# A change to a kernel

A Trainium2 kernel in Tile. Each change is traced through the code before it is run; then its result is given, and at the end why.

## The inputs

From the reference program:

~~~python
D_MODEL = 1024
BATCH = 1
SEQ = 1024
DEPTH = 2
SB_HEADS = 8
SB_HEAD_DIM = 64
SB_WIDTH = SB_HEADS * SB_HEAD_DIM
RET_HEADS = 4
RET_HEAD_DIM = 128
RET_WIDTH = RET_HEADS * RET_HEAD_DIM
EVEN_IN = 3 * SB_WIDTH + 4 * RET_WIDTH
GLA_HEADS = 4
GLA_DK = 128
GLA_DV = 256
GLA_K_WIDTH = GLA_HEADS * GLA_DK
GLA_V_WIDTH = GLA_HEADS * GLA_DV
GLA_GATE_RANK = 16
GLA_GATE_TAU = 16.0
ODD_IN = 2 * GLA_K_WIDTH + 2 * GLA_V_WIDTH + GLA_GATE_RANK
D_FF = 2816
CONV_WIDTH = 3
Q_BLOCK = 128
RET_CHUNK = 128
GLA_CHUNK = 64
ROPE_BASE = 10000.0
EPS = 1e-6
N_EVEN = (DEPTH + 1) // 2
N_ODD = DEPTH // 2
kernel_name = "hybrid_stickbreak_retention_gla_convffn"
_drawn_inputs = setup_inputs
def setup_inputs(seed: int = 0) -> dict:
    key = jax.random.key(seed)
    ks = jax.random.split(key, 20)
    f32 = jnp.float32
    def nrm(k, shape, scale):
        return jax.random.normal(k, shape, f32) * scale
    return {
        'x': nrm(ks[0], (BATCH, SEQ, D_MODEL), 1.0),
        'mix_norm_g': 1.0 + nrm(ks[1], (DEPTH, D_MODEL), 0.02),
        'even_w_in': nrm(ks[2], (N_EVEN, D_MODEL, EVEN_IN), D_MODEL ** -0.5),
        'sb_q_gain': 1.0 + nrm(ks[3], (N_EVEN, SB_HEAD_DIM), 0.02),
        'sb_k_gain': 1.0 + nrm(ks[4], (N_EVEN, SB_HEAD_DIM), 0.02),
        'ret_out_gain': 1.0 + nrm(ks[5], (N_EVEN, RET_HEAD_DIM), 0.02),
        'even_w_out': nrm(ks[6], (N_EVEN, SB_WIDTH + RET_WIDTH, D_MODEL), (SB_WIDTH + RET_WIDTH) ** -0.5),
        'odd_w_in': nrm(ks[7], (N_ODD, D_MODEL, ODD_IN), D_MODEL ** -0.5),
        'gla_w_alpha': nrm(ks[8], (N_ODD, GLA_GATE_RANK, GLA_K_WIDTH), GLA_GATE_RANK ** -0.5),
        'gla_b_alpha': nrm(ks[9], (N_ODD, GLA_K_WIDTH), 0.1),
        'gla_out_gain': 1.0 + nrm(ks[10], (N_ODD, GLA_DV), 0.02),
        'odd_w_out': nrm(ks[11], (N_ODD, GLA_V_WIDTH, D_MODEL), GLA_V_WIDTH ** -0.5),
        'ffn_norm_g': 1.0 + nrm(ks[12], (DEPTH, D_MODEL), 0.02),
        'ffn_w_up': nrm(ks[13], (DEPTH, D_MODEL, 2 * D_FF), D_MODEL ** -0.5),
        'ffn_conv_w': nrm(ks[14], (DEPTH, CONV_WIDTH, D_FF), CONV_WIDTH ** -0.5),
        'ffn_conv_b': nrm(ks[15], (DEPTH, D_FF), 0.01),
        'ffn_w_down': nrm(ks[16], (DEPTH, D_FF, D_MODEL), D_FF ** -0.5),
    }
def setup_inputs(seed=0):
    import zlib
    import numpy as np
    out = dict(_drawn_inputs(seed))
    spreads = {}
    factors = {'sb_q_gain': 8.0,
     'sb_k_gain': 8.0,
     'ret_out_gain': 4.598,
     'gla_b_alpha': 2.909,
     'gla_out_gain': 6.198,
     'ffn_norm_g': 2.784,
     'ffn_conv_b': 7.837}
    for name, (base, spread) in spreads.items():
        noise = np.random.default_rng([zlib.crc32(name.encode()), seed]).standard_normal(out[name].shape)
        drawn = base * np.exp(spread * noise) if base else spread * noise
        out[name] = __import__('jax').numpy.asarray(drawn.astype(out[name].dtype))
    for name, factor in factors.items():
        out[name] = (out[name] * factor).astype(out[name].dtype)
    return out
~~~

## The kernel

This version passes the check below. Parts that the changes do not touch are left out, as marked.

~~~python
import collections
import contextlib
import functools
import itertools
import numpy as np
import concourse.bass as bass
import concourse.tile as tile
from concourse import mybir
F32 = mybir.dt.float32
F32R = mybir.dt.float32r
BF16 = mybir.dt.bfloat16
AF = mybir.ActivationFunctionType
ALU = mybir.AluOpType
PSUM = bass.MemoryType.PSUM
P = 128
T = 1024
D = 1024
NC = 8
NF = 22
EPS = 1e-6
HALVES = (slice(0, 512), slice(512, 1024))
class Trunk:
# ... lines 23 to 27 left out
    def op(self, p):
        return [self.big[p >= 12].tile([P, 512], F32R, tag=f"s{p}{t}", name="op", bufs=1) for t in "hl"]
    def pj(self, name, tag="pj"):
        return self.psum.tile([P, 512], F32, tag=tag, name=name, bufs=2)
    def stat(self, name, tag="st"):
        return self.psum.tile([P, 512], F32, tag=tag, name=name, bufs=1)
# ... lines 34 to 47 left out
        hi = self.wp.tile([P, 512], F32R, tag="wh", name="wh", bufs=6)[:, :n]
        self.last_hi = nc.scalar.copy(hi, x).ins
        lo = self.wp.tile([P, 512], F32R, tag="wl", name="wl", bufs=6)[:, :n]
# ... lines 51 to 54 left out
    def unit(self, ps, ops, half, c, last=NC - 1):
# ... lines 56 to 58 left out
        hi, lo = ops[c // per]
# ... lines 60 to 63 left out
    def begin(self, gen):
        if gen is not None:
            wait = next(gen, None)
            if wait is not None:
# ... lines 68 to 83 left out
        for (srcs, body), after in zip(units, [u[0] for u in units[1:]] + [then]):
# ... lines 85 to 116 left out
        hi, lo = ws[c // 2]
# ... lines 118 to 145 left out
        nc.vector.tensor_tensor(lo, x, hi.bitcast(F32), op=ALU.subtract)
        ps = self.stat(name)
        nc.tensor.matmul(ps, self.ones_r, hi, start=True, stop=False)
        nc.tensor.matmul(ps, self.ones_r, lo, start=False, stop=True)
# ... lines 150 to 152 left out
        nc.scalar.activation(out, mean, AF.Ln, scale=k, bias=self.eps)
# ... lines 154 to 156 left out
        nc.vector.scalar_tensor_tensor(out if res is None else res, tmp, 1.5, out, op0=ALU.add, op1=ALU.mult)
    def norm_begin(self, pool, bufs=1, tags=("ssum0", "ssum1", "nsq")):
# ... lines 159 to 164 left out
        add = (nc.gpsimd if add_on_pool else nc.vector).tensor_tensor
# ... lines 166 to 183 left out
        hi, lo = [self.xs.tile([P, T], F32R, tag="xs", name=n, bufs=16) for n in ("xhi", "xlo")]
# ... lines 185 to 189 left out
    def norm_end(self, tok, second="O", parts=None):
        nc = self.nc
        self.rstd = self.cp.tile([P, T], F32, tag="rstd", name="rstd", bufs=1)
# ... lines 193 to 215 left out
    def out_left(self, wsrc, d, get, engine, early, third=False):
# ... lines 217 to 224 left out
        def add(o, a, b, op=ALU.subtract):
            nc.gpsimd.tensor_tensor(raw[o], raw[a], raw[b], op=op)
        def sums():
            load("21")
            load("22")
            raw["s2"] = get("s2")
            add("21", "11", "21")
            add("s2", "22", "21")
        load("11")
        if early:
            sums()
# ... lines 236 to 242 left out
        if not early:
            sums()
        if third:
# ... lines 246 to 253 left out
        if not third:
            add("12", "12", "s2")
            yield operand("12")
    def out_lefts(self, wsrc, ds, n, engine=None, early=False, third=False):
        def get(i):
            def f(k):
                if i == 0 and k != "s2" and engine is None and not early:
# ... lines 261 to 264 left out
        ops = [self.out_left(wsrc, d, get(i), engine, early, third) for i, d in enumerate(ds)]
        made = [[], []]
        for _ in range(n):
            for i in range(2):
                made[i].append(next(ops[i]))
        return [itertools.chain(m, o) for m, o in zip(made, ops)]
    def out_sum(self, cat, k, c, engine):
        i, j = c, c + 4
        t1, t2 = HALVES
        x, y, w, z = cat[i][:, t1], cat[i][:, t2], cat[j][:, t1], cat[j][:, t2]
# ... lines 275 to 278 left out
        engine.tensor_tensor(o, a, b, op=ALU.subtract)
    def out_hi(self, cat, k, c):
        i, j = c, c + 4
        b = cat[i if k in (1, 5, 7) else j][:, HALVES[k in (3, 5, 6)]]
        if k not in self.right[c]:
            self.right[c][k] = self.op(self.slot[c, k])
        return self.nc.scalar.copy(self.right[c][k][0], b).ins
    def out_lo(self, cat, k, c, engine):
        i, j = c, c + 4
        b = cat[i if k in (1, 5, 7) else j][:, HALVES[k in (3, 5, 6)]]
        hi, lo = self.right[c][k]
        return engine.tensor_tensor(lo, b, hi.bitcast(F32), op=ALU.subtract).ins
    def out_split(self, cat, k, c, engine):
        return self.out_hi(cat, k, c), self.out_lo(cat, k, c, engine)
# ... lines 293 to 298 left out
    def out_first(self, cat, res, norm, mm, gate):
        nc, tc = self.nc, self.tc
        self.xs.release()
        self.big = [None, tc.alloc_tile_pool(name="big1", bufs=1, side="right", reuse_waits="tile")]
        self.right = [{} for _ in range(4)]
        self.slot = {(c, k): o + c for k, o in ((7, 0), (5, 4), (4, 8), (1, 12), (2, 16), (3, 20), (6, 24))
                     for c in range(4)}
        for k in (1, 2, 3, 6):
            for c in range(4):
                self.right[c][k] = self.op(self.slot[c, k])
# ... lines 309 to 318 stand in the diff
            for _ in mm:
                pass
            for c in range(4):
                H(1, c)
            next(norm)
            for c in range(4):
                L(1, c, g)
            for c in range(3):
# ... lines 327 to 358 stand in the diff
        banks = {}
        begin = {}
        def product(bank, k):
            lefts = [next(o) for o in ops]
# ... lines 363 to 372 stand in the diff
            else:
                order = [(p, c, m) for some in ((cs[:3], cs[3:]) if k == 2 else (cs,))
                         for m in range(3) for c in some for p in range(2)]
            for p, c, m in order:
                left, right = lefts[p][m == 2], self.right[c][k][m == 1]
                nc.tensor.matmul(banks[bank, p], left[:, c * P:(c + 1) * P], right,
                                 start=(start and c == cs[0] and m == 0), stop=(c == cs[-1] and m == 2),
                                 skip_group_check=True)
        def sums(block, bank, end):
            for p, d in enumerate(ds):
                d, s = d + (4 if block[0] == "2" else 0), HALVES[block[1] == "2"]
                if (block, p) not in begin:
                    begin[block, p] = h[d][:, s] if not part else \
                        self.rr.tile([P, 512], F32, tag="rr", name="rr", bufs=8)
                    nc.sync.dma_start(begin[block, p], res[d][:, s])
                x = begin[block, p]
                i = nc.vector.tensor_tensor(h[d][:, s] if end else x, banks[bank, p], x, op=ALU.add)
                self.last_sum = i.ins
        product("x", 1)
        yield
        if third:
# ... lines 394 to 399 stand in the diff
            yield
            product("x", 6)
            yield
# ... lines 403 to 408 stand in the diff
            product("x", 5)
            sums("22", "x", True)
            sums("12", "x", True)
            product("z", 4)
            sums("21", "z", True)
            return
        sums("11", "x", False)
        yield
        product("y", 2)
        if not part:
            sums("11", "y", True)
        product("x", 6)
        sums("21", "x", False)
        yield
        product("z", 7)
        sums("22", "z", False)
        if part:
            sums("11", "y", True)
        yield
        product("x", 5)
        sums("22", "x", True)
        product("z", 4)
        sums("21", "z", True)
        product("x", 3)
        sums("12", "x", True)
    def sb_qk(self, pool, begin=None):
        nc = self.nc
        q, k = [[self.lp.tile([P, T], F32R, tag="L", name="qk", bufs=10) for _ in range(n)] for n in (2, 3)]
        rows = slice(0, 64), slice(64, 128)
        es = [None] * 4
        def split(st, s, ts, key):
            gain = self.cols[:, key:key + 1]
            for hd in range(2):
                own = rows[hd]
                nc.scalar.activation(ts[hd][own, s], st[own], AF.Copy, scale=gain[own])
            for hd in range(2):
                own, other = rows[hd], rows[1 - hd]
                t = ts[hd][own, s]
                low = ts[2][own, s] if key else ts[hd][other, s]
                nc.vector.scalar_tensor_tensor(low, st[own], gain[own], t.bitcast(F32), op0=ALU.mult, op1=ALU.subtract)
            if key:
                for hd in range(2):
                    nc.gpsimd.tensor_copy(ts[hd][rows[1 - hd], s], ts[hd][rows[hd], s])
        def evac(tp, ps):
            if begin and tp > 1:
                e = [begin() for _ in range(2)]
            else:
                e = [pool.tile([P, 512], F32, tag=t, name=t, bufs=2) for t in ("e0", "e1")]
            es[tp] = e[0]
            rt = self.rstd_tok[:, 2 * tp:2 * tp + 2]
            for j in range(2):
                js = slice(j * 256, (j + 1) * 256)
                nc.scalar.activation(e[1][:, js], ps[:, js], AF.Square, scale=rt[:, j:j + 1])
# ... lines 462 to 481 left out
            s = HALVES[tp // 2]
            yield 2
            for i, ts in enumerate((q, k)):
                st = self.stat("st")
                for j in range(4):
                    o = j % 2 * 256 + i * P
                    nc.tensor.transpose(st[:, j * P:(j + 1) * P], es[tp - 1 + j // 2][:, o:o + P], self.ident)
                split(st, s, ts, i)
                yield 3
        return q, k, evac
    def sb_attend(self, q, k, v, vc, cat, pool):
# ... lines 493 to 508 left out
        def weights(z, hd, b, e, end):
            n = e - b
            r = pool.tile([P, 513], F32, tag="r", name="r", bufs=3)
            rest = r[:, :n]
# ... lines 513 to 515 left out
            if e == end:
                first = 1.0
            else:
                first = r[:, n:n + 1]
# ... lines 520 to 528 left out
            tp = self.psum.tile([P, 512], F32, tag="T", name="T", bufs=2)
# ... lines 530 to 538 left out
                ob[0] = self.psum.tile([P, 512], F32, tag="O", name="O", bufs=1)
# ... lines 540 to 571 left out
        rot = self.lp.tile([P, T], F32, tag="L", name="rot", bufs=10)
        def evac(half, ps):
            s = HALVES[half]
            t = pool.tile([P, 512], F32, tag="e0", name="e0", bufs=2)
# ... lines 576 to 581 left out
    def ret_attend(self, h, q, k, v, vc, cat, pool, com):
# ... lines 583 to 586 left out
        kz = self.lp.tile([P, T], F32, tag="L", name="kz", bufs=10)
        for s in HALVES:
            tp = self.psum.tile([P, 512], F32, tag="T", name="kzT", bufs=2)
# ... lines 590 to 592 left out
            nc.scalar.activation(kz[:, s], tp, AF.Copy, scale=zeta)
            yield 1
        state = None
        for half, s in enumerate(HALVES):
            sc = self.psum.tile([P, 512], F32, tag="T", name="sc", bufs=2)
# ... lines 598 to 600 left out
            st = pool.tile([P, 512], F32, tag="st", name="st", bufs=2)
            nc.vector.scalar_tensor_tensor(
                st.rearrange("p (a b) -> p a b", b=P), sc.rearrange("p (a b) -> p a b", b=P), dcol,
                self.causal.unsqueeze(1).broadcast_to([P, 4, P]), op0=ALU.mult, op1=ALU.mult)
            yield 1
            ob = self.psum.tile([P, 512], F32, tag="O", name="ro", bufs=1)
            for j in range(4):
                n = half * 4 + j
# ... lines 609 to 611 left out
                nc.tensor.matmul(ob[:, js], vn, st[:, js], start=True, stop=(n == 0))
# ... lines 613 to 624 left out
            if half == 1:
                self.flush()
            if h == 3 and half == 1:
                sq, o = ob, com.tile([P, 512], F32, tag="e1", name="e1", bufs=2)
                nc.scalar.activation(o, ob, AF.Copy, scale=self.cols[:, 2:3])
                nc.scalar.activation(sq, ob, AF.Square)
            else:
                sq, o = [pool.tile([P, 512], F32, tag=t, name=t, bufs=1) for t in ("e3", "e5")]
                nc.scalar.activation(sq, ob, AF.Square)
                nc.scalar.activation(o, ob, AF.Copy, scale=self.cols[:, 2:3])
            def norm(s=s, sq=sq, o=o, last=(h == 3 and half == 1)):
                hi = com.tile([P, 512], F32R, tag="e0", name="e4h", bufs=2) if last else \
                    pool.tile([P, 512], F32R, tag="e4", name="e4h", bufs=1)
                lo = pool.tile([P, 512], F32R, tag="e2", name="e6", bufs=1)
                nc.scalar.copy(hi, sq)
                nc.vector.tensor_tensor(lo, sq, hi.bitcast(F32), op=ALU.subtract)
                yield 2
                ps = self.stat("rs", "O" if last else "st")
# ... lines 643 to 653 left out
                nc.scalar.activation(e, e, AF.Exp, scale=-0.5)
# ... lines 655 to 664 left out
            if h == 3 and half == 1:
# ... lines 666 to 668 left out
    def gate_products(self):
        ps = [self.pj("pj") for _ in range(2)]
        ops, parts = self.ahead
        for _ in parts:
            pass
        def mms():
            for c in (0, *range(NC - 1, 0, -1)):
                for half in range(2):
                    self.unit(ps[half], ops, half, c, last=1)
                    self.tick()
                yield True
        return ps, mms()
# ... lines 681 to 696 stand in the diff
        self.zeros = pool.tile([P, 1], F32, name="zeros")
        self.ident_bf = pool.tile([P, P], BF16, name="ident_bf")
        self.mneg = pool.tile([P, P], BF16, name="mneg")
        neg = self.wp.tile([P, 512], F32, tag="wr", name="neg", bufs=6)[:, :P]
        nc.sync.dma_start(neg, a["con"][:, 2 * P:])
        nc.vector.tensor_copy(self.ident_bf, self.ident)
        nc.vector.tensor_copy(self.mneg, neg)
        nc.vector.memset(self.zeros, 0.0)
        self.zeros = self.zeros.broadcast_to([P, 512])
    def even_mixer(self, pss, res):
        nc, tc, a = self.nc, self.tc, self.a
        self.pending, self.ahead, self.split_engine = [], None, None
        cat = [self.ap.tile([P, T], F32, tag="ac", name="cat", bufs=8) for _ in range(NC)]
        def values(com, u, tags=()):
            v = com.tile([P, NC, 256], F32, tag="v", name="v", bufs=2)
            def evac(tp, ps):
                for tb in (2 * tp, 2 * tp + 1):
                    nc.scalar.activation(v[:, tb, :], ps[:, tb % 2 * 256:(tb % 2 + 1) * 256], AF.Copy,
                                         scale=self.rstd_tok[:, tb:tb + 1])
            return v, self.project_tok([a["we_v"][u, 0], a["we_v"][u, 1]], evac, tags)
        with tc.tile_pool(name="lp", bufs=1, reuse_waits="tile") as self.lp, \
                tc.tile_pool(name="com", bufs=1, reuse_waits="tile") as com:
            self.mixer_constants(com)
            with tc.tile_pool(name="sb", bufs=1, reuse_waits="tile") as pool:
# ... lines 721 to 731 left out
                def raw_gate(h):
                    def evac(half, ps):
                        c = cat[4 + h][:, HALVES[half]]
                        nc.vector.tensor_tensor(c, ps, self.rstd[:, HALVES[half]], op=ALU.mult)
                        t = com.tile([P, 512], F32, tag="e1", name="sg", bufs=2)
                        self.gate_sig = nc.scalar.activation(t, c, AF.Sigmoid).ins
# ... lines 738 to 745 left out
                for _ in self.work([work], [a["we_t"][8]]):
                    pass
# ... lines 748 to 752 left out
                nc.gpsimd.tensor_tensor(self.cos, self.cos, self.rstd, op=ALU.mult)
                nc.gpsimd.tensor_tensor(self.sin, self.sin, self.rstd, op=ALU.mult)
                for p in range(4):
# ... lines 756 to 770 left out
                    with tc.manual_schedule(engines=self.MANUAL):
                        self.weave(attend, (work, (80, 48, 80, 64)[p]), 72 * P + 24 * self.PAUSE)
                        for _ in work:
                            pass
                v = v[2]
            with tc.tile_pool(name="ret", bufs=1, reuse_waits="tile") as pool:
# ... lines 777 to 800 left out
                group = self.gate(cat, res, com, ps, mm)
# ... lines 802 to 814 left out
        hi, lo = self.right[c][k] = self.op(self.slot[c, k])
        nc.scalar.activation(hi, x, AF.Copy, scale=g)
        nc.vector.scalar_tensor_tensor(lo, x, g, hi.bitcast(F32), op0=ALU.mult, op1=ALU.subtract)
    def gla_split(self, k, c, x, engine):
        nc = self.nc
        hi, lo = self.right[c][k] = self.op(self.slot[c, k])
        i = nc.scalar.copy(hi, x)
        engine.tensor_tensor(lo, x, hi.bitcast(F32), op=ALU.subtract)
        return i.ins
    def gla_mixed(self, c, h):
        t1, t2 = HALVES
        def split(k, x):
            hi, lo = self.right[c][k] = self.op(self.slot[c, k])
            i = self.nc.scalar.copy(hi, x).ins
            self.nc.vector.tensor_tensor(lo, x, hi.bitcast(F32), op=ALU.subtract)
            if k == 6:
                self.t2_hi = i
# ... lines 832 to 840 left out
    def project_pair(self, u, v, fin, pool, s2, ahead=False):
# ... lines 842 to 845 left out
        banks = {}
        def product(bank, k):
            hi, lo = next(ops)
            start = bank not in banks
            if start:
                banks[bank] = self.psum.tile([P, 512], F32, tag="T" if bank == "z" else "pj", name="pp", bufs=2)
            ps = banks[bank]
            for c in range(4):
                bh, bl = self.right[c][k]
                w = slice(c * P, (c + 1) * P)
                nc.tensor.matmul(ps, hi[:, w], bh, start=(start and c == 0), stop=False, skip_group_check=True)
                nc.tensor.matmul(ps, hi[:, w], bl, start=False, stop=False, skip_group_check=True)
                nc.tensor.matmul(ps, lo[:, w], bh, start=False, stop=(c == 3), skip_group_check=True)
            return ps
        def add(x, y, o=None):
# ... lines 861 to 892 left out
    def gla_values(self, s, ops, vt, tags=("pj", "z", "T")):
        nc = self.nc
        banks = {}
        def product(bank, k):
            hi, lo = next(ops)
            start = bank not in banks
            if start:
                tag = tags["xyz".index(bank)]
                banks[bank] = [self.psum.tile([P, 512], F32, tag=tag, name="pv", bufs=2) for _ in range(2)]
            for i in range(4):
                ps = banks[bank][i // 2][:, (i % 2) * 256:(i % 2 + 1) * 256]
                t = slice(i * P, (i + 1) * P)
                for j in range(2):
                    bh, bl = self.right[2 * s + j][k]
                    w = slice(j * 256, (j + 1) * 256)
                    nc.tensor.matmul(ps, bh[:, t], hi[:, w], start=(start and j == 0 and i % 2 == 0), stop=False,
                                     skip_group_check=True)
                    nc.tensor.matmul(ps, bl[:, t], hi[:, w], start=False, stop=False, skip_group_check=True)
                    nc.tensor.matmul(ps, bh[:, t], lo[:, w], start=False, stop=(j == 1), skip_group_check=True)
        def out(bank, t, cols, first=False):
# ... lines 913 to 965 left out
        nc.scalar.activation(ek, ek, AF.Exp, scale=1.0 / 16)
# ... lines 967 to 976 left out
        for _ in self.project_pair(self.a["wod_t"][h], self.a["wod_t"][4 + h], fin, pool, s2):
# ... lines 978 to 995 left out
    def gla_attend(self, h, q, k, v, fac, pool):
# ... lines 997 to 999 left out
        cat = [self.ap.tile([P, T], F32, tag="ac", name="go", bufs=8) for _ in range(2)]
# ... lines 1001 to 1007 left out
        for half, s in enumerate(HALVES):
            sc = self.psum.tile([P, 512], F32, tag="T", name="gsc", bufs=2)
# ... lines 1010 to 1012 left out
            st = pool.tile([P, 512], F32, tag="st", name="gst", bufs=2)
# ... lines 1014 to 1028 left out
                    cb = self.psum.tile([P, 512], F32, tag="O", name="gcb", bufs=1)[:, :256]
# ... lines 1030 to 1039 left out
            sq = self.psum.tile([P, 512], F32, tag="T", name="sq", bufs=2)
# ... lines 1041 to 1054 left out
    def odd_mixer(self, start, dec, outs, res):
# ... lines 1056 to 1092 left out
        for _ in itertools.chain(*mixed[:2]):
            pass
        for _ in itertools.islice(works[0], 2):
            pass
        for _ in itertools.chain(*mixed[2:]):
            pass
        for _ in works[0]:
            pass
        t2_hi = self.t2_hi
        for i, (x, half) in enumerate(self.late):
            with self.tc.issue_after(t2_hi) if i > 1 else contextlib.nullcontext():
                self.square_sum(x, halves=(half,))
# ... lines 1105 to 1116 left out
        nc.scalar.copy(self.walpha, raw)
        nc.gpsimd.tensor_tensor(self.walpha[64:], raw[64:], self.walpha[64:].bitcast(F32), op=ALU.subtract)
# ... lines 1119 to 1123 left out
        nc.vector.tensor_tensor(self.rstd2, self.rstd, self.rstd, op=ALU.mult)
# ... lines 1125 to 1131 left out
        def step(n):
            for _ in itertools.islice(work, n):
                pass
# ... lines 1135 to 1146 left out
        for h in range(4):
# ... lines 1148 to 1152 left out
            if h == 2:
                v.append(self.vp.tile([P, NC, 512], F32, tag="v", name="gv", bufs=1))
                for s in range(2):
                    for _ in self.gla_values(s, self.value_operands(1, s), v[1]):
                        pass
            o = self.gla_attend(h, *e[h], v[h // 2], fac[h], p2)
            gates = self.gla_gates(h, o, p1, s2(), None if h < 3 else later)
            if h < 3:
                for _ in gates:
                    pass
# ... lines 1163 to 1166 left out
        self.lg = pool("lg", "right")
        self.rr = pool("rr", "right")
        cat = []
# ... lines 1170 to 1174 left out
        free = [self.slot[c, k] for k in self.ORDER for c in range(4)]
        old, self.slot = self.right, dict(zip(
# ... lines 1177 to 1179 left out
        new = [{} for _ in range(4)]
        hi, lo = functools.partial(self.out_hi, cat), functools.partial(self.out_lo, cat)
        def split(k, c):
            hi(k, c)
            lo(k, c, nc.gpsimd)
        def product():
            self.right = old
            next(gates)
            self.right = new
        def end():
            x, t = later.pop(0)
# ... lines 1191 to 1199 stand in the diff
        def pull(i):
            while True:
                yield made[i].popleft() if made[i] else next(lefts[i])
        def left():
# ... lines 1204 to 1261 stand in the diff
        p1.release()
        return
    def sums_psum(self, x, g, banks, split):
        nc = self.nc
# ... lines 1266 to 1273 stand in the diff
        yield split(7, b)
        v(b, x[3], gb, a, op0=ALU.mult, op1=ALU.subtract)
        v(a, x[2], gb, a, op0=ALU.mult, op1=ALU.subtract)
        split(5, b)
        yield split(4, a)
    def ffn_direct(self, c, k, h, gi):
        nc = self.nc
        d, s = {1: (c, HALVES[0]), 2: (c + 4, HALVES[0]), 3: (c + 4, HALVES[1])}[k]
        g = self.gains[:, gi * NC + d:gi * NC + d + 1]
        hi, lo = self.right[c][k] = self.op(self.slot[c, k])
        nc.scalar.activation(hi, h[d][:, s], AF.Copy, scale=g)
        nc.vector.scalar_tensor_tensor(lo, h[d][:, s], g, hi.bitcast(F32), op0=ALU.mult, op1=ALU.subtract)
    def ffn_mixed(self, cs, h, gi, banks):
        nc = self.nc
        t1, t2 = HALVES
        def split(c, k, x):
            hi, lo = self.right[c][k] = self.op(self.slot[c, k])
            i = nc.scalar.copy(hi, x)
            j = nc.vector.tensor_tensor(lo, x, hi.bitcast(F32), op=ALU.subtract)
            return i.ins, j.ins
        sums = []
        for c in cs:
            d = gi * NC + c
            g = self.gains[:, d:d + 1], self.gneg[:, 4 * gi - 4 + c:4 * gi - 3 + c], self.gains[:, d + 4:d + 5]
            x = h[c][:, t1], h[c][:, t2], h[c + 4][:, t1], h[c + 4][:, t2]
            sums.append(self.sums_psum(x, g, banks(c), functools.partial(split, c)))
        for _ in range(3):
            last = [next(x) for x in sums][-1]
        return last
# ... lines 1303 to 1313 left out
    def up_operands(self, raw, s2):
# ... lines 1315 to 1318 left out
        g(a21, a11, a21, op=ALU.subtract)
        g(s2, a22, a21, op=ALU.subtract)
# ... lines 1321 to 1325 left out
        g(a12, a12, s2, op=ALU.subtract)
        yield self.operand(a12)
    def put(self, j, k, x):
        nc = self.nc
        t = self.ap.tile([P, T], F32R, tag="ac", name="put", bufs=8)
        hi, lo = t[:, :512], t[:, 512:]
        nc.scalar.copy(hi, x)
        nc.vector.tensor_tensor(lo, x, hi.bitcast(F32), op=ALU.subtract)
        nc.sync.dma_start(self.bsp[j // 2][k], t.bitcast(F32))
    def ffn_up(self, layer, j, pools, first=None, mid=None, squares=None, stats=None):
        nc = self.nc
        cw = self.conv[:, j * 4:j * 4 + 4]
        t1, t2 = HALVES
# ... lines 1339 to 1341 left out
        if first is None:
            s2 = pool.tile([P, 512], F32, tag="s2", name="s2", bufs=1)
            ops = self.up_operands(self.up_weights(layer, j), s2)
        else:
            ops = first
        banks = {}
        lefts = {}
        def product(bank, k, cs=range(4)):
            if k not in lefts:
                lefts[k] = next(ops)
            hi, lo = lefts[k]
            start = bank not in banks
            if start:
                banks[bank] = self.pj("up", ("z", "T")[self.nup % 2])
                self.nup += 1
            ps = banks[bank]
            for c in cs:
                bh, bl = self.right[c][k]
                w = slice(c * P, (c + 1) * P)
                nc.tensor.matmul(ps, hi[:, w], bh, start=(start and c == 0), stop=False, skip_group_check=True)
                nc.tensor.matmul(ps, hi[:, w], bl, start=False, stop=False, skip_group_check=True)
                nc.tensor.matmul(ps, lo[:, w], bh, start=False, stop=(c == 3), skip_group_check=True)
            return ps
# ... lines 1365 to 1368 left out
        if first is not None:
# ... lines 1370 to 1382 left out
        def gate(s, x):
            o = s.start
            us = u[:, 2 + o:514 + o]
            if first is not None and o:
                nc.scalar.copy(us, x)
                x = us
            ev(us, x, self.rstd[:, s], ALU.mult)
            c = self.pj("uc")
            nc.scalar.activation(c, u[:, o:o + 512], AF.Identity, scale=cw[:, 0:1], bias=cw[:, 3:4])
            nc.vector.scalar_tensor_tensor(c, u[:, o + 1:o + 513], cw[:, 1:2], c, op0=ALU.mult, op1=ALU.add)
            nc.vector.scalar_tensor_tensor(c, u[:, o + 2:o + 514], cw[:, 2:3], c, op0=ALU.mult, op1=ALU.add)
            self.silu(c)
            g = pools[1].tile([P, 512], F32, tag="g", name="g", bufs=2)
            ev(g, c, self.rstd[:, s], ALU.mult)
            return g
# ... lines 1398 to 1439 left out
    def load_a(self, g, k, m):
# ... lines 1441 to 1448 left out
        self.nc.sync.dma_start(t, src[:, HALVES[k in ("21", "22")]])
# ... lines 1450 to 1454 left out
        hi, lo = self.dops[g, m, str(k)] = self.op(self.dslot[m, k])
        self.nc.sync.dma_start(hi.bitcast(F32), t[:, :512])
        self.nc.sync.dma_start(lo.bitcast(F32), t[:, 512:])
    def mix_a(self, g, k, m):
        tt = self.nc.gpsimd.tensor_tensor
        a11, a21, a22 = [self.da[g, m, i] for i in ("11", "21", "22")]
        if k == 1:
            tt(a21, a11, a21, op=ALU.subtract)
        else:
            s2 = self.da[g, m, "s2"] = self.da.get((g, m, "s2")) or self.stage_a(g, m, "s2")
            tt(s2, a22, a21, op=ALU.subtract)
    def prep_a(self, g, k, m):
# ... lines 1467 to 1472 left out
        elif k == 3:
            tt(a12, a12, s2, op=ALU.subtract)
# ... lines 1475 to 1479 left out
    def ffn_down(self, h, after, before_last):
        nc = self.nc
        steps = [(g, k) for g in range(len(self.GROUPS)) for k in self.ORDER]
        sets = [("z", "z", "T", "T"), ("pj", "pj", "O", "st")]
        banks = {}
        t1, t2 = HALVES
        target = {1: (0, t1), 2: (0, t1), 6: (4, t1), 7: (4, t2), 5: (4, t2), 4: (4, t1), 3: (0, t2)}
        def multiply(g, k, m, n):
            start, end = m == 0 and k in (1, 2, 7), m == self.GROUPS[g] - 1
            bank = {1: "x", 6: "x", 5: "x", 3: "x", 2: "y", 7: "z", 4: "z"}[k]
            if start:
                tag = sets[(g + (k == 1)) % 2][n]
                banks[bank, n] = self.psum.tile([P, 512], F32, tag=tag, name="dn",
                                                bufs=2 if tag in ("z", "T", "pj") else 1)
            ps = banks[bank, n]
# ... lines 1495 to 1520 left out
    def layer(self, cat, group, wout, res, gi, layer, after, final, bsp, hsp):
# ... lines 1522 to 1528 left out
        if not final:
            self.big[0] = pool("big0", "right")
            for k in (7, 5, 4):
                for c in range(4):
                    self.right[c][k] = self.op(self.slot[c, k])
            h += [self.ap.tile([P, T], F32, tag="ac", name="h", bufs=8) for d in range(NC)]
            lefts, made = list(self.lefts), [collections.deque(), collections.deque()]
            def pull(i):
                while True:
                    yield made[i].popleft() if made[i] else next(lefts[i])
            def make():
                for i in range(2):
# ... lines 1541 to 1576 stand in the diff
                    pass
        begin = self.last_sum
        for _ in self.out_group((2, 3), self.out_lefts(wout, (2, 3), 0, nc.vector), h, res, False):
            pass
        self.rr.release()
        free = [self.slot[c, k] for k in self.ORDER for c in range(4)]
        self.slot = dict(zip([(c, k) for c in range(2) for k in (1, 2, 3, 6, 7, 5, 4)] +
                             [(c, k) for k in (1, 3, 2, 6, 7, 5, 4) for c in (2, 3)], free))
        self.right = [{} for _ in range(4)]
        wk = [pool("wk0"), pool("wk1")]
        s2 = wk[0].tile([P, 512], F32, tag="s2", name="s2", bufs=1)
        ops = self.up_operands(self.up_weights(layer, 0), s2)
        ops = itertools.chain([next(ops) for _ in range(4)], ops)
        self.norm_begin(self.lg, 3, ("glo", "glo", "glo"))
        self.ntmp = [wk[1].tile([P, 512], F32, tag="g", name="nsq", bufs=2) for _ in HALVES] + \
            [self.lg.tile([P, 512], F32, tag="glo", name="nsq", bufs=3)]
        def banks(c):
            if c < 3:
                return self.stat("mx", "O"), self.stat("mx", "st")
            return self.pj("mx"), self.pj("mx")
        for c in range(2):
            with tc.issue_after(begin):
# ... lines 1599 to 1602 left out
                self.ffn_mixed((c,), h, gi, banks)
# ... lines 1604 to 1606 left out
        def squares():
            for i in range(2):
                ps = self.pj("sq")
                nc.scalar.activation(ps, h[2][:, HALVES[i]], AF.Square)
# ... lines 1611 to 1614 left out
        memory = [(wk[1], "b11"), (wk[1], "t1"), (wk[1], "d"), (wk[0], "p")]
# ... lines 1616 to 1618 left out
        first = [ops, lambda: self.ffn_mixed((2, 3), h, gi, banks), squares,
                 lambda: self.norm_end(False, "pj", parts)]
# ... lines 1621 to 1625 left out
        for j in range(NF):
            self.ffn_up(layer, j, wk, *(first if j == 0 else ()))
# ... lines 1628 to 1635 left out
        self.dslot = self.slot
        left = [pool("sa0"), pool("sa1")]
        names = [f"{n}{m}" for m in range(3) for n in ("a21", "a22", "s2")]
        tags = [(self.slot[3, k] >= 12, f"s{self.slot[3, k]}{t}") for k in self.ORDER for t in "hl"]
# ... lines 1640 to 1667 left out
        def before_last():
            if not final:
                with tc.issue_after(self.last_hi):
                    nc.scalar.preload_act_table_set("natural_log_exp_and_others")
                free = [self.slot[c, k] for c in (2, 3) for k in self.ORDER] + \
# ... lines 1673 to 1697 left out
    def run(self):
        nc, tc, a = self.nc, self.tc, self.a
        with tc.tile_pool(name="cp", bufs=1) as self.cp, \
# ... lines 1701 to 1703 left out
            self.psum = tc.alloc_tile_pool(name="psm", bufs=1, space=PSUM)
            self.xs = tc.alloc_tile_pool(name="xs", bufs=1, side="right", reuse_waits="tile")
# ... lines 1706 to 1714 left out
            ps = self.psum.tile([P, 512], F32, tag="T", name="warm", bufs=2)
# ... lines 1716 to 1759 left out
            res = [a["xT"][c] for c in range(NC)]
            cat, group = self.even_mixer(pss, res)
# ... lines 1762 to 1848 left out
~~~

## The check

Each version is built for the chip and then run in the instruction-level simulator with its race detector on. The run must end, and the outputs must be finite and agree with the reference within bounds. A version can fail by a data race, a semaphore race, a deadlock, NaN or inf, wrong values, a read of memory that it has not written, or a refusal by the build. The simulator fills memory that was never written with NaN and refuses most reads of bytes that still belong to an earlier tile. Tile gives a tile its slot at its first write; tiles of one tag take their slots in the order in which the code first writes them, while other ready work may be reordered; a deadlock over slots is found when the kernel is built.

## Change 1, to the kernel above

~~~diff
--- before.py
+++ after.py
@@ -309,10 +309,10 @@
         v, g = nc.vector, nc.gpsimd
         sp = functools.partial(self.out_split, cat)
         self.h = []
-        group = self.out_group((0, 1), self.lefts, self.h, res, True, third="wz")
+        group = self.out_group((0, 1), self.lefts, self.h, res, True, third=True)
         H = functools.partial(self.out_hi, cat)
         L = functools.partial(self.out_lo, cat)
-        self.sums = [None] * 4
+        self.sums, self.last = [None] * 4, [None] * 2
         with tc.manual_schedule(engines=self.MANUAL):
             next(norm)
             next(norm)
@@ -327,32 +327,57 @@
                 H(2, c)
             for _ in norm:
                 pass
+            for c in range(3):
+                H(3, c)
             self.sums[0] = self.out_sums(cat, 0, [self.stat("mx", "O"), self.stat("mx", "st")])
-            next(self.sums[0])
             gate(0, 0)
-            self.last_silu = gate(1, 0)
+            gate(1, 0)
             for c in range(3):
                 L(2, c, g)
             next(group)
-            next(self.sums[0])
-            gate(0, 1)
-            H(2, 3)
-            L(2, 3, v)
-            gate(1, 1)
+            first, _, low, _ = self.sums[0]
+            first(6)
+            low(6)
+            for half, k in ((0, 2), (1, 3)):
+                x = gate(half, 1)
+                hi, _ = self.right[3][k]
+                nc.scalar.copy(hi, x)
+                if half == 0:
+                    for c in range(3):
+                        L(3, c, g)
+                self.last[half] = x
+            for half, k in ((0, 2), (1, 3)):
+                hi, lo = self.right[3][k]
+                v.tensor_tensor(lo, self.last[half], hi.bitcast(F32), op=ALU.subtract)
+                nc.scalar.copy(cat[7][:, HALVES[half]], self.last[half])
             next(group)
         return group
     def out_sums(self, cat, c, banks):
         t1, t2 = HALVES
         x, y = cat[c], cat[c + 4]
-        def split(k, x):
-            if k not in self.right[c]:
-                self.right[c][k] = self.op(self.slot[c, k])
-            hi, lo = self.right[c][k]
-            self.nc.scalar.copy(hi, x)
-            self.nc.vector.tensor_tensor(lo, x, hi.bitcast(F32), op=ALU.subtract)
-        self.nc.scalar.activation(banks[0], x[:, t2], AF.Copy, scale=-1.0)
-        yield
-        yield from self.sums_psum((x[:, t1], x[:, t2], y[:, t1], y[:, t2]), (1.0, None, 1.0), banks, split)
+        b11, b12, b21, b22 = x[:, t1], x[:, t2], y[:, t1], y[:, t2]
+        a, b = banks
+        v, copy = self.nc.vector, self.nc.scalar.copy
+        bank = {6: a, 7: b, 5: b, 4: a}
+        copy(a, b12)
+        def low(*ks):
+            for k in ks:
+                hi, lo = self.right[c][k]
+                v.tensor_tensor(lo, bank[k], hi.bitcast(F32), op=ALU.subtract)
+        def high(*ks):
+            for k in ks:
+                if k not in self.right[c]:
+                    self.right[c][k] = self.op(self.slot[c, k])
+                copy(self.right[c][k][0], bank[k])
+        def first(*ks):
+            v.tensor_tensor(b, b22, a, op=ALU.subtract)
+            v.tensor_tensor(a, b11, b, op=ALU.add)
+            high(*(ks or (6, 7)))
+        def second():
+            v.tensor_tensor(b, b22, a, op=ALU.subtract)
+            v.tensor_tensor(a, b21, a, op=ALU.subtract)
+            high(5, 4)
+        return first, second, low, high
     def out_group(self, ds, ops, h, res, part, cs=range(4), third=False):
         nc = self.nc
         t1, t2 = HALVES
@@ -363,10 +388,10 @@
             start = (bank, 0) not in banks
             if start:
                 for p in range(2):
-                    if third and bank in third:
+                    if third and bank == "z":
                         banks[bank, p] = self.stat("out", ("O", "st")[p])
                     else:
-                        banks[bank, p] = self.pj("out", {"x": "z", "y": "T", "z": "T" if third else "pj"}[bank])
+                        banks[bank, p] = self.pj("out", {"x": "z", "y": "T", "z": "pj", "w": "pj"}[bank])
             if not third or k not in (1, 2, 3):
                 order = [(p, c, m) for c in cs for p in range(2) for m in range(3)] if third and k == 6 else \
                     [(p, c, m) for p in range(2) for c in cs for m in range(3)]
@@ -394,6 +419,7 @@
             product("y", 2)
             yield
             product("w", 3)
+            yield
             sums("11", "x", False)
             yield
             sums("11", "y", True)
@@ -403,6 +429,7 @@
             sums("12", "w", False)
             yield
             product("z", 7)
+            yield
             sums("21", "x", False)
             sums("22", "z", False)
             yield
@@ -681,16 +708,15 @@
     def gate(self, cat, res, pool, ps, mm):
         nc, norm = self.nc, self.last_norm
         self.lefts = self.out_lefts(self.a["wo_e"], (0, 1), 2, third=True)
-        u = [None, None]
         def evac(half, step):
             s = HALVES[half]
+            x = ps[half]
             if step == 0:
-                t = pool.tile([P, 512], F32, tag="e0", name="e0", bufs=2)
-                nc.vector.tensor_tensor(t, ps[half], self.rstd[:, s], op=ALU.mult)
-                u[half] = t
-                return nc.scalar.activation(t, t, AF.Silu).ins
+                nc.vector.tensor_tensor(x, x, self.rstd[:, s], op=ALU.mult)
+                nc.scalar.activation(x, x, AF.Silu)
             else:
-                return nc.vector.tensor_tensor(cat[7][:, s], cat[7][:, s], u[half], op=ALU.mult).ins
+                nc.vector.tensor_tensor(x, x, cat[7][:, s], op=ALU.mult)
+            return x
         return self.out_first(cat, res, norm, mm, evac)
     def mixer_constants(self, pool):
         nc, a = self.nc, self.a
@@ -1191,9 +1217,6 @@
             nc.vector.tensor_tensor(x, x, t, op=ALU.mult)
         def chain(c, banks=None):
             return self.out_sums(cat, c, banks or [self.stat("mx", "O"), self.stat("mx", "st")])
-        def rest(x):
-            for _ in x:
-                pass
         product()
         lefts = self.out_lefts(a["wo_o"], (0, 1), 0, third=True)
         made = [collections.deque(), collections.deque()]
@@ -1204,58 +1227,65 @@
             for i in range(2):
                 made[i].append(next(lefts[i]))
         self.h = []
-        group = self.out_group((0, 1), [pull(i) for i in range(2)], self.h, res, True, (0, 1, 3, 2), "w")
+        group = self.out_group((0, 1), [pull(i) for i in range(2)], self.h, res, True, (0, 1, 3, 2), True)
         with tc.manual_schedule(engines={mybir.EngineType.DVE, mybir.EngineType.Activation}):
             product()
             product()
             c0 = chain(0)
-            next(c0)
             product()
             for c in range(4):
                 hi(1, c)
-            next(c0)
+            c0[0]()
             for c in range(4):
                 lo(1, c, nc.gpsimd)
             left()
             product()
-            next(c0)
+            c0[2](6)
             product()
+            c0[2](7)
+            c0[1]()
             end()
             split(2, 0)
             split(2, 1)
             product()
             end()
             left()
-            rest(c0)
+            c0[2](5, 4)
             end()
             split(2, 3)
             end()
             split(2, 2)
             next(group)
             c1 = chain(1)
-            next(c1)
-            next(c1)
-            for c in (0, 1, 3, 2):
-                split(3, c)
+            c1[0]()
+            split(3, 0)
+            split(3, 1)
+            c1[2](6, 7)
+            c1[1]()
             left()
-            next(c1)
+            c1[2](5, 4)
+            split(3, 3)
+            split(3, 2)
             next(group)
-            rest(c1)
-            c3, c2 = chain(3), chain(2, [self.pj("mx") for _ in range(2)])
-            for x in (c3, c2):
-                next(x)
-                next(x)
-            next(c3)
-            rest(c3)
+            c3 = chain(3)
+            c3[0]()
             self.h += [self.ap.tile([P, T], F32, tag="ac", name="h", bufs=8) for d in range(NC)]
             next(group)
+            c3[2](6, 7)
+            next(group)
+            next(group)
+            c2 = chain(2, [self.pj("mx", "T") for _ in range(2)])
+            c2[0]()
             left()
+            c3[1]()
+            c2[2](6)
             next(group)
-            next(c2)
+            c3[2](5, 4)
+            c2[2](7)
             next(group)
-            rest(c2)
+            c2[1]()
             left()
-            next(group)
+            c2[2](5, 4)
             next(group)
             for _ in group:
                 pass
@@ -1266,8 +1296,7 @@
         v = nc.vector.scalar_tensor_tensor
         a, b = banks
         ga, gn, gb = g
-        if gn is not None:
-            nc.scalar.activation(a, x[1], AF.Copy, scale=gn)
+        nc.scalar.activation(a, x[1], AF.Copy, scale=gn)
         v(b, x[3], gb, a, op0=ALU.mult, op1=ALU.add)
         v(a, x[0], ga, b, op0=ALU.mult, op1=ALU.add)
         yield split(6, a)
@@ -1541,36 +1570,38 @@
                     made[i].append(next(lefts[i]))
             self.lefts[:] = [pull(i) for i in range(2)]
             s = self.sums
+            _, second, low, high = s[0]
             with tc.manual_schedule(engines={mybir.EngineType.DVE, mybir.EngineType.Activation}):
-                for c in range(3):
-                    self.out_hi(cat, 3, c)
-                    self.out_lo(cat, 3, c, nc.gpsimd)
+                high(7)
                 make()
-                self.out_hi(cat, 3, 3)
-                self.out_lo(cat, 3, 3, nc.vector)
-                for _ in s[0]:
-                    pass
-                s[1] = self.out_sums(cat, 1, [self.pj("mx") for _ in range(2)])
-                next(s[1])
+                low(7)
+                second()
+                low(5, 4)
                 next(group)
-                next(s[1])
-                make()
-                for _ in s[1]:
-                    pass
+                s[1] = self.out_sums(cat, 1, [self.stat("mx", "O"), self.stat("mx", "st")])
+                s[1][0]()
+                next(group)
+                s[1][2](6)
                 next(group)
                 s[2] = self.out_sums(cat, 2, [self.pj("mx", "T") for _ in range(2)])
+                s[2][0]()
+                make()
+                s[1][2](7)
+                s[2][2](6)
+                next(group)
+                next(group)
                 s[3] = self.out_sums(cat, 3, [self.pj("mx") for _ in range(2)])
-                for c in (2, 3):
-                    next(s[c])
-                    next(s[c])
+                s[3][0]()
+                s[2][2](7)
+                s[1][1]()
+                s[3][2](6, 7)
+                make()
+                s[1][2](5, 4)
                 next(group)
-                make()
-                next(group)
-                for c in (2, 3):
-                    next(s[c])
-                for c in (2, 3):
-                    for _ in s[c]:
-                        pass
+                s[2][1]()
+                s[3][1]()
+                s[2][2](5, 4)
+                s[3][2](5, 4)
                 next(group)
                 nc.scalar.preload_act_table_set("natural_log_exp_and_others")
                 for _ in group:
~~~

### Trace

1. Hunks in order.
 - `out_first`: `third=True`; `self.last` added; H(3,c) moved here for c<3; the head-3 gate product stays in the `ps` banks (tag `pj`); `right[3][2]` and `right[3][3]` are filled from PSUM; `cat[7]` is written last.
 - `out_sums`: generator replaced by four closures `first, second, low, high` over banks a and b.
 - `out_group`: bank `w` moves to tag `pj`, `z` to `O`/`st`; one `yield` added after `product("w", 3)` and one after `product("z", 7)`.
 - `gate`: SBUF temporary `e0` dropped, PSUM updated in place.
 - odd mixer: sequence rewritten with closures; c2 on tag `T`.
 - `sums_psum`: the `gn is not None` guard dropped.
 - `layer`: sequence rewritten; s[1] on `O`/`st`, s[2] on `T`, s[3] on `pj`.

2. Does the algebra of `out_sums` hold? Old: a=-b12, b=b22-b12, a=b11+b (operand 6), b is operand 7, then b=b22-a and a=b21-a. New: a=b12, b=b22-a, a=b11+b, then `v.tensor_tensor(b, b22, a, ...)` and `v.tensor_tensor(a, b21, a, ...)`. The values are identical. Map `{6: a, 7: b, 5: b, 4: a}` matches.

3. Operand legality. VectorE may take at most one tensor input from PSUM (the Trainium skill, PSUM page). `first` reads b22 with a, then b11 with b: one PSUM input each. `low` reads a bank and SBUF `hi`. `gate` reads x with `rstd`, then x with `cat[7]`. All outputs to PSUM are fp32. Closed.

4. `out_first`, head 3. Operand 2 at c=3 is `cat[7]` first half, operand 3 is the second half; `for half, k in ((0, 2), (1, 3))` agrees. The raw `cat[7]` is read by the gate multiply before `nc.scalar.copy(cat[7][:, HALVES[half]], self.last[half])`. The tiles `right[3][2]`, `right[3][3]` exist from `for k in (1, 2, 3, 6)`. H(3,c) for c<3 reads cat[4..6] only. Closed.
 The `ps` banks now hold both `pj` buffers until that copy. Before it the group has issued only x (tag `z`); y (tag `T`) follows. Neither asks for `pj`. Closed.

5. Are banks overwritten before `low` has read them? Layer s[0]: `first(6)`, `low(6)`, later `high(7)`, `low(7)`, `second()`, `low(5, 4)`: each low precedes the overwrite. Odd c0: (6), (7), second, (5,4). c1, c3 and c2 keep the same order. Layer s[1]: (6), (7), second, (5,4); s[2] and s[3] likewise. Closed.

6. Steps of the new group with `third`, counted from the generator:
 - #1 x1, #2 y2, #3 w3, #4 sums 11 from x, #5 sums 11 from y, #6 `product("x", 6)`, #7 sums 12 from w, #8 z7, #9 sums 21 and 22, #10 the rest.
 Old count: #3 was w3 plus sums 11 from x, #4 sums y, #5 x6, #6 sums w, #7 z7 with sums. In the old layer both `next(s[c])` pairs for c=2,3 ran operand 6's split before the `next(group)` that is #5. The count agrees with passing code.

7. Odd mixer. #1 after `split(2, 2)`, #2 after `split(3, 2)`, #3 after `c3[0]()`, #4 and #5 after `c3[2](6, 7)`. Then c2 is created on `T` (y was last read at #5), `c2[0]()` writes operands 6 and 7 high, `c2[2](6)` the low, then #6 is x6. c0, c1 and c3 have operand 6 high and low by then. Then #7, `c2[1]()`, `c2[2](5, 4)`, and #8 is z7 on `O`/`st` after c3's final `low`. All seven operands precede their products. Closed.

8. Even layer. `out_first` makes two `next(group)` calls: #1 and #2. In `layer`:
 - after `low(5, 4)`: #3 w3, on the two `pj` buffers, free after the `cat[7]` copy;
 - `s[1][0]()`, then #4; `s[1][2](6)`, then #5;
 - s[2] on `T`, `s[2][0]()`, `make()`, `s[1][2](7)`, `s[2][2](6)`;
 - then `next(group)` twice: #6 and #7;
 - only then `s[3] = self.out_sums(cat, 3, [self.pj("mx") for _ in range(2)])` and `s[3][0]()`.
 Is operand 6 of c=3 written by #6? x6 covers `cs=range(4)` in this call, so its order is c=0,1,2,3 with p=0,1 and m=0..2.

9. Writers of `right[3][6]`: the tiles are created by `self.right[c][k] = self.op(self.slot[c, k])` in `out_first`, slot 24+3=27, tags `s27h` and `s27l` in `big1`. Creation writes nothing. H and L run for k=1,2,3 only, and the head-3 gate writes k=2,3. `s[0]` writes `right[0][6]`, s[1] `right[1][6]`, s[2] `right[2][6]`. The writer for c=3 is `high` inside `s[3][0]()` and then `s[3][2](6, 7)`, both traced after #6. `right[3][6]` is found in the dictionary, so no KeyError stops the trace.

10. Could the hidden lines rescue it? Lines 1522 to 1528 of `layer` are left out. An extra `next(group)` there would only bring x6 earlier. The visible lines before the block reassign k in (7, 5, 4) only, and the old code wrote operand 6 of c=3 from its own `next(s[c])`. Scheduling cannot rescue it either: a read traced before the write carries no dependency on it; the later write waits on the read instead.

11. Can s[3] simply be thought earlier? Its `pj` banks are held by w until #7, which follows #6 in the generator. The printed order has x6 before sums 12, so c=3 is unready at #6.

12. At #6, c=3, p=0, m=0: `nc.tensor.matmul(banks[bank, p], left..., right, ...)` takes `right[3][6][0]`, a tile with no earlier write and hence no slot from a write. This is a read of unwritten memory, whether reported while building or in the simulator.

13. Remaining places. z7 at #8 needs `O`/`st`: s[1]'s `low(5, 4)` precedes it. s[2] and s[3] have operand 7 high and low. Closed. `sums_psum` is now called from `ffn_mixed` alone in the printed lines, with `gn` a real access pattern. Readers of `self.last_silu` are not among the printed lines; nothing is concluded.

14. Weighing: algebra, banks and the odd path close. The even layer's x6 reads c=3's operand before its only writer, on every schedule. The forecast is a read of memory never written; a build-time refusal of the slotless tile is the lesser possibility.

Verdict before the run: it reads memory that it has not written, or goes out of bounds (chance of passing: 4 in 100).

### Result

The version read memory that it had not written, or went out of bounds.

~~~text
RuntimeError: Attempt to read data for sbuf tensor op_5657 (id: 768) accessed memory that's potentially conflicting with
  - xlo_196 (line 184, 
~~~

## Trying a fix

Steps 8, 9 and 12 found this: `product("x", 6)` reads `right[3][6]` before `s[3][0]()` writes it. The message's `op_5657` (id 768) fits that unwritten tile. The overlapped `xlo_196` (line 184) belonged to `xs`, released before `big1` was opened. The message is cut after that line number.

~~~diff
--- before.py
+++ after.py
@@ -425,7 +425,7 @@
             sums("11", "y", True)
             yield
+            sums("12", "w", False)
+            yield
             product("x", 6)
-            yield
-            sums("12", "w", False)
             yield
             product("z", 7)
@@ -1590,5 +1590,4 @@
                 s[2][2](6)
                 next(group)
-                next(group)
                 s[3] = self.out_sums(cat, 3, [self.pj("mx") for _ in range(2)])
                 s[3][0]()
@@ -1596,4 +1595,5 @@
                 s[1][1]()
                 s[3][2](6, 7)
+                next(group)
                 make()
                 s[1][2](5, 4)
~~~

The sum of `w` now frees both `pj` banks before `s[3]` takes them, and `x6` follows the high and low of operand 6 at all four c. The count of `next(group)` is unchanged, and the odd mixer still has operand 6 ready. `z7` still follows the last use of `O`/`st`. The remaining risks are a slot cycle in left-out operand code under the manual schedule, or another hidden fault. Chance of passing: 82 in 100.

The patched version passed the check.

The run confirms that the new order removes the refused read; the patched version was not run on a chip. The patch cures the fault and keeps the closures and bank tags of the change. It gives up running the c=3 part of x6 beside the sum of `w` in `layer`, where that part now waits for `s[3]`, whose banks wait for that sum. The odd mixer shares the swap, though its operand 6 was ready before. No hunk was run alone.

## Why change 1 failed

The rule, from the check's text, is that the simulator refuses most reads of bytes that still belong to an earlier tile; creating a tile writes nothing. In the passing kernel, `next(s[c])` ran twice for c=2,3 before the step holding x6, with w on `O`/`st`, so `pj` was open to `s[3]`.

By the code, a chip's matmul would add products of stale bytes into the output, so it would be harmed too (not run).

The trace in hindsight. The forecast was right, and by the real cause. Steps 8 and 9 decided it, with the count of step 6, and they hold. Step 11 saw why `s[3]` could not simply come earlier: w held `pj` until #7, and the patched version changes exactly that. Step 10 touched left-out lines of `layer`, and the two runs bear out its conclusion. Step 1 is too broad where it says that `z` moves to `O`/`st`: with `third="wz"` the old even layer already had `z` there, so only the odd mixer's `z` moves, from `T`. The result settles the doubt in step 12: the tile had an address, and the refusal came over bytes of an earlier tile. The first failure did not test the clean accounts of the banks and of the odd mixer; the patched version passes with both in place, the odd mixer with x6 and the sum of w swapped.

To carry over. When yields are added to a generator that issues products, or its callers are reordered, number each `next()` in every caller and check that each product's operands, for all columns, are written before the step that multiplies them.
